# A change to a kernel

A Trainium2 kernel in Tile. Each change is traced through the code before it is run; then its result is given, and at the end why.

## The inputs

From the reference program:

~~~python
D_MODEL = 2048
BATCH = 1
SEQ = 512
DEPTH = 1
CHUNK = 64
Q_BLOCK = 128
HEAD_DIM = 128
N_HEADS = 4
BRANCH_W = N_HEADS * HEAD_DIM
N_BRANCH = 3
LEFT_CHUNKS = 8
BAND = (LEFT_CHUNKS + 1) * CHUNK
MAX_REL = 128
N_REL = 2 * MAX_REL + 1
QKVG_COLS = N_BRANCH * 4 * BRANCH_W
IN_COLS = QKVG_COLS + N_HEADS + N_BRANCH * D_MODEL
EPS = 1e-6
NEG = -1e30
kernel_name = "hybrid_fox_chunkrel_stickbreak_gated"
_drawn_inputs = setup_inputs
def setup_inputs(seed: int = 0) -> dict:
    key = jax.random.key(seed)
    ks = jax.random.split(key, 10)
    f32 = jnp.float32
    x = jax.random.normal(ks[0], (BATCH, SEQ, D_MODEL), f32)
    norm_g = 1.0 + 0.02 * jax.random.normal(ks[1], (DEPTH, D_MODEL), f32)
    w_in = jax.random.normal(ks[2], (DEPTH, D_MODEL, IN_COLS), f32) * D_MODEL ** -0.5
    b_f = 3.0 + 0.1 * jax.random.normal(ks[3], (DEPTH, N_HEADS), f32)
    b_gate = 0.02 * jax.random.normal(ks[4], (DEPTH, N_BRANCH * D_MODEL), f32)
    qk_norm_g = 1.0 + 0.02 * jax.random.normal(ks[5], (DEPTH, 4, HEAD_DIM), f32)
    rel_bias = 0.5 * jax.random.normal(ks[6], (DEPTH, N_HEADS, N_REL), f32)
    w_up = jax.random.normal(ks[7], (DEPTH, N_BRANCH, BRANCH_W, D_MODEL), f32) * BRANCH_W ** -0.5
    w_out = jax.random.normal(ks[8], (DEPTH, D_MODEL, D_MODEL), f32) * D_MODEL ** -0.5
    return {"x": x, "norm_g": norm_g, "w_in": w_in, "b_f": b_f, "b_gate": b_gate,
            "qk_norm_g": qk_norm_g, "rel_bias": rel_bias, "w_up": w_up, "w_out": w_out}
def setup_inputs(seed=0):
    import zlib
    import numpy as np
    out = dict(_drawn_inputs(seed))
    spreads = {}
    factors = {'norm_g': 7.098, 'b_f': 22.229, 'b_gate': 8.0, 'qk_norm_g': 8.0, 'rel_bias': 3.167}
    for name, (base, spread) in spreads.items():
        noise = np.random.default_rng([zlib.crc32(name.encode()), seed]).standard_normal(out[name].shape)
        drawn = base * np.exp(spread * noise) if base else spread * noise
        out[name] = __import__('jax').numpy.asarray(drawn.astype(out[name].dtype))
    for name, factor in factors.items():
        out[name] = (out[name] * factor).astype(out[name].dtype)
    return out
~~~

## The kernel

This version passes the check below. Parts that the changes do not touch are left out, as marked.

~~~python
import math
from contextlib import ExitStack
import concourse.bass as bass
import concourse.tile as tile
from concourse import mybir
from concourse._compat import with_exitstack
F32 = mybir.dt.float32
F32R = mybir.dt.float32r
BF16 = mybir.dt.bfloat16
AF = mybir.ActivationFunctionType
ALU = mybir.AluOpType
AX = mybir.AxisListType
P = 128
S = 512
D = 2048
HD = 128
NH = 4
W = 512
NB = 3
KT = D // P
QB = S // P
DT = D // P
UK = 8
NQ = 4
HS = S // 2
EPS = 1e-6
NEG = -1e30
SCALE = HD ** -0.5
LA = 2
A, B, C = 0, 1, 2
Q, K, V, G = 0, 1, 2, 3
PE, ACT, DVE, POOL = 0, 1, 2, 3
MARGIN = 0.25
class Event:
    def __init__(self, t=None):
        self.t = t
class Slots:
    def __init__(self, n, kept=0):
        self.free, self.kept = [0.0] * n, kept
class Task:
    def __init__(self, gen, slack, ready):
        self.gen, self.slack, self.ready = gen, slack, ready
        self.prev, self.fin = None, 0.0
        self.engine = self.cost = self.due = self.wait = None
class Flow:
    LATE = (0.3, 0.12, 0.12, 0.2)
    def __init__(self):
        self.clock = [0.0] * 4
        self.idle = [0.0] * 4
        self.now = self.fin = 0.0
        self.tasks = []
    def set(self, event):
        event.t = self.fin
    def give(self, slots, n=1):
        slots.free += [self.fin] * n
    def spawn(self, gen, slack, ready=None):
        task = Task(gen, slack, self.now if ready is None else ready)
        self.tasks.append(task)
        self.advance(task)
    def advance(self, task):
        while True:
            self.ready = task.ready
            w = task.wait
            if w is None:
                w = next(task.gen, None)
                if w is None:
                    self.tasks.remove(task)
                    task.engine = None
                    return
            task.wait = w
            if isinstance(w, Event):
                if w.t is None:
                    return
                task.ready = max(task.ready, w.t)
            elif callable(w):
                if not w():
                    return
            elif isinstance(w[0], Slots):
                slots, n = w
                if len(slots.free) < n + (slots.kept if task.slack > 1 else 0):
                    return
                slots.free.sort()
                task.ready = max(task.ready, slots.free[n - 1])
                del slots.free[:n]
            else:
                task.engine, task.cost = w[:2]
                if task.engine != task.prev:
                    task.ready = max(task.ready, task.fin)
                    if task.engine == PE:
                        task.ready += MARGIN
                task.due = w[2] if len(w) > 2 else task.ready + task.slack
                return
            task.wait = None
    def run(self):
        while self.tasks:
# ... lines 96 to 99 left out
            for t in self.tasks:
                if t.engine is not None:
                    key = (max(self.clock[t.engine], t.ready), t.due)
                    if best is None or key < best[0]:
                        best = key, t
            assert best is not None, [
                (t.gen.__qualname__.split(".")[-1], t.gen.gi_frame.f_lineno,
                 (len(t.wait[0].free), t.wait[1]) if isinstance(t.wait, tuple) else "event") for t in self.tasks]
            (start, _), t = best
# ... lines 109 to 117 left out
def mm_us(n, x=1):
    return x * max(0.115, n / 2400 + 0.0133)
def act_us(n, x=1):
    return x * (0.075 + 0.00095 * n)
def dve_us(n, x=1):
    return x * (0.1 + 0.00105 * n)
def pool_us(n, x=1):
    return x * (0.2 + 0.0022 * n)
@with_exitstack
def hybrid_kernel(
    ctx: ExitStack,
    tc: tile.TileContext,
    xT: bass.AP,
    xn: bass.AP,
# ... lines 132 to 138 left out
):
    nc = tc.nc
    PS = bass.MemoryType.PSUM
    cp = ctx.enter_context(tc.tile_pool(name="cp", bufs=1))
    xp = ctx.enter_context(tc.tile_pool(name="xp", bufs=NX))
    wp = ctx.enter_context(tc.tile_pool(name="wp", bufs=3))
    tp = ctx.enter_context(tc.tile_pool(name="tp", bufs=NT))
    sp = ctx.enter_context(tc.tile_pool(name="sp", bufs=8))
    dp = ctx.enter_context(tc.tile_pool(name="dp", bufs=1, space=bass.MemoryType.DRAM))
    pa = ctx.enter_context(tc.tile_pool(name="pa", bufs=4, space=PS))
    pt = ctx.enter_context(tc.tile_pool(name="pt", bufs=4, space=PS))
    uid = [0]
    def nm(s):
        uid[0] += 1
        return f"{s}_{uid[0]}"
    flow = Flow()
    spawn, set_, give = flow.spawn, flow.set, flow.give
    t2s, atts, raws, xps = Slots(NT, KEPT), Slots(4), Slots(NR), Slots(NX)
    accs = [Slots(2), Slots(1), Slots(1)]
    def t2(s, dt=F32):
        return tp.tile([P, S], dt, tag="t2", name=nm(s))
    def small(s):
        return sp.tile([P, 1], F32, tag="small", name=nm(s))
    def acc(i=0):
        return pa.tile([P, S], F32, tag=f"acc{i}", name=nm("acc"), bufs=1 if i else 2)
    def att():
        return pt.tile([P, S], F32, tag="att", name=nm("att"))
    def f(ap):
        return ap.bitcast(F32)
    def blk(i):
        return slice(i * P, (i + 1) * P)
    LH, RH = slice(0, HS), slice(HS, S)
    def two(ap):
        return ap.rearrange("p (h s) -> p h s", h=2)
    class Parts:
        def __init__(self, s, ev=None):
            self.t = xp.tile([P, 2, 2, HS], F32R, tag="x", name=nm(s))
            self.hi, self.lo = self.t[:, :, 0, :], self.t[:, :, 1, :]
            self.ev = ev or [Event(), Event()]
        def half(self, i):
            return self.t[:, i, 0, :], self.t[:, i, 1, :], self.ev[i]
        def both(self, i):
            return self.t[:, i, :, :], self.t[:, i, 0, :], self.ev[i]
    def pair_of(name, dt=F32R):
        return t2(name + "h", dt), t2(name + "l", dt)
    def split(hi, lo, src, n, ev=None, due=(), hi_ev=None):
        yield (ACT, act_us(n), *due)
        nc.scalar.activation(hi, src, AF.Copy)
        if hi_ev is not None:
            set_(hi_ev)
        yield (DVE, dve_us(n), *due)
        nc.vector.tensor_sub(lo, src, f(hi))
        if ev is not None:
            set_(ev)
    def minus(to, a, b):
        nc.vector.scalar_tensor_tensor(to, a, -1.0, b, op0=ALU.mult, op1=ALU.subtract)
    def mm3(ps, lh, ll, rh, rl, start, stop, more=False):
        nc.tensor.matmul(ps, lh, rh, start=start, stop=False, skip_group_check=more)
        nc.tensor.matmul(ps, lh, rl, start=False, stop=False, skip_group_check=more)
        nc.tensor.matmul(ps, ll, rh, start=False, stop=stop, skip_group_check=more)
    def mm(ps, w, x, start=False, stop=False, more=False):
        nc.tensor.matmul(ps, w, x, start=start, stop=stop, skip_group_check=more)
    line = [0.0, 0.0]
    def landing(ready, kb):
        line[0] = max(line[0], ready) + 0.5
        line[1] = max(line[1], line[0] + 1.0) + kb / 370.0
        return line[1] + 1.5
    def fetch(to, src, ready, kb):
        nc.sync.dma_start(to, src)
        return Event(landing(ready, kb))
    def add_up(to, src, ready, kb):
        nc.gpsimd.dma_start(to, src, accum_op=ALU.add)
        line[1] = max(line[1], ready + 1.0) + kb / 170.0
        return Event(line[1] + 2.5)
    def stored(slots, n, kb):
        slots.free += [landing(flow.fin, kb)] * n
    nc.scalar.preload_act_table_set("natural_log_exp_and_others")
    small_in = cp.tile([P, consts.shape[1]], F32, name="small_in")
    nc.scalar.dma_start(small_in, consts)
    gn = small_in[:, 0:KT]
    gqk = small_in[:, KT:KT + 4]
    bfc = small_in[:, KT + 4:KT + 5]
    bg = small_in[:, KT + 5:KT + 5 + NB * DT]
    wf = small_in[:, KT + 5 + NB * DT:].rearrange("p (k h) -> p k h", h=NH)
    epsc = cp.tile([P, 1], F32, name="epsc")
    nc.gpsimd.memset(epsc, EPS)
    nhepsc = cp.tile([P, 1], F32, name="nhepsc")
    nc.gpsimd.memset(nhepsc, -0.5 * EPS)
    tmpc = t2("tmpc")
    onef, zerof, nu_f = tmpc[:, blk(0)], tmpc[:, blk(1)], tmpc[:, blk(2)]
    nc.gpsimd.memset(onef, 1.0)
    nc.gpsimd.memset(zerof, 0.0)
    ones_r = cp.tile([P, P], F32R, name="ones_r")
    nc.vector.tensor_copy(ones_r, onef)
    identf = cp.tile([P, P], F32, name="identf")
    nc.gpsimd.affine_select(out=identf, in_=onef, pattern=[[1, P]], base=0, channel_multiplier=-1,
                            compare_op=ALU.is_equal, fill=0.0)
    identb = cp.tile([P, P], BF16, name="identb")
    nc.vector.tensor_copy(identb, identf)
    mska = cp.tile([P, P], BF16, name="mska")
    nc.gpsimd.affine_select(out=nu_f, in_=zerof, pattern=[[-1, P]], base=0, channel_multiplier=1,
                            compare_op=ALU.is_ge, fill=NEG)
    nc.vector.tensor_copy(mska, nu_f)
    mskc = cp.tile([P, P], F32, name="mskc")
    nc.gpsimd.affine_select(out=mskc, in_=zerof, pattern=[[-1, P]], base=0, channel_multiplier=1,
                            compare_op=ALU.is_gt, fill=NEG)
    gq = cp.tile([P, 4], F32, name="gq")
    nc.vector.tensor_copy(gq, gqk)
    for c in (0, 2):
        nc.vector.tensor_scalar_mul(gq[:, c:c + 1], gqk[:, c:c + 1], SCALE)
    t2s.free.pop()
    ctx.enter_context(tc.manual_schedule(engines={mybir.EngineType.PE, mybir.EngineType.Activation,
                                                  mybir.EngineType.DVE, mybir.EngineType.Pool,
                                                  mybir.EngineType.SP}))
    units = []
    side = {}
    cur = [0]
    def at(u, g):
        side.setdefault(u, []).append(g)
    class Unit:
        def __init__(self, mms, after=None, shape=(UK, P), srcs=()):
            self.shape, self.mms, self.after, self.srcs = list(shape), mms, after, srcs
            self.ready_hi, self.ready, self.there, self.raw = Event(), Event(), Event(), None
        def source_there(self):
            return self.there
        def source(self):
            return self.raw
        def split_done(self):
            give(raws)
    def raw_tile(shape=(UK, P)):
        return wp.tile([P] + list(shape), F32, tag="raw", name=nm("raw"), bufs=NR)
    def load_unit(u):
        if isinstance(u, Pair):
            if u is u.task.units[0]:
                yield from u.task.load()
            return
        for s in u.srcs:
            yield raws, 1
            t = raw_tile(u.shape)
            to = t
            if len(s.shape) > len(t.shape):
                to = t.rearrange("p (c k) m -> p c k m", c=s.shape[1])
            u.raw = t
            u.there.t = fetch(to, s, flow.ready, 4 * u.shape[0] * P * P // 1024).t
    def prep(u):
        n = u.shape[0] * P
        u.hi = wp.tile([P] + u.shape, F32R, tag="wh", name=nm("wh"), bufs=LA + 1)
        u.lo = wp.tile([P] + u.shape, F32R, tag="wl", name=nm("wl"), bufs=LA + 1)
        yield u.source_there()
        yield from split(u.hi, u.lo, u.source(), n, u.ready, hi_ev=u.ready_hi)
        u.split_done()
    raw_hi = [Event() for _ in range(KT)]
    raw_ev = [Event() for _ in range(KT)]
    scaled_ev = [Event() for _ in range(KT)]
    used_q = [Event() for _ in range(KT)]
    f_used = [Event() for _ in range(KT)]
    x1 = [Parts("x1", [raw_ev[k], Event()]) for k in range(UK)]
    x2 = [Parts("x2", [raw_ev[k + UK]] * 2) for k in range(UK)]
    xs = x1 + x2
    t23 = [None] * UK
    t4 = [None] * (UK // 2)
    xraw, x_in = [None] * KT, [Event() for _ in range(KT)]
    first_ps = att()
    atts.free.pop()
    nc.vector.memset(first_ps, 0.0)
    xps.free.clear()
    xnat, xns = [None] * UK, Slots(4)
    xps.free += [0.0] * 4
    n_in = [Event() for _ in range(NQ * QB)]
    ssq = cp.tile([P, QB, NQ], F32, name="ssq")
    def prep_x(kt):
        due = (5.0 + 2.9 * KORD.index(kt),)
        yield x_in[kt]
        x, g = xraw[kt], gn[:, kt:kt + 1]
        yield (ACT, act_us(S), *due)
        nc.scalar.activation(xs[kt].hi, two(x), AF.Copy, scale=g)
        set_(raw_hi[kt])
        yield (DVE, dve_us(S), *due)
        nc.vector.scalar_tensor_tensor(xs[kt].lo, two(x), g, f(xs[kt].hi), op0=ALU.mult, op1=ALU.subtract)
        set_(raw_ev[kt])
        yield (POOL, 0.8, *due)
        nc.gpsimd.tensor_scalar_mul(x, x, g)
        set_(scaled_ev[kt])
    def rsqrt(y, ps, n, tmp, size, done=None):
        t, w, v = tmp
        yield ACT, act_us(size)
        nc.scalar.activation(t, ps, AF.Ln, bias=epsc, scale=1.0 / n)
        yield ACT, act_us(size)
        nc.scalar.activation(v, ps, AF.Identity, bias=nhepsc, scale=-0.5 / n)
        if done is not None:
            done()
        yield ACT, act_us(size)
        nc.scalar.activation(t, t, AF.Exp, scale=-0.5)
        yield ACT, act_us(size)
        nc.scalar.activation(w, t, AF.Square)
        yield DVE, dve_us(size)
        nc.vector.tensor_mul(w, w, v)
        yield DVE, dve_us(size)
        nc.vector.scalar_tensor_tensor(y, w, 1.5, t, op0=ALU.add, op1=ALU.mult)
    rstd, rstd_ev = cp.tile([P, S], F32, name="rstd"), Event()
    def norm_x():
        for i in range(NQ * QB):
            yield n_in[i]
            yield ACT, 0.75, 16.0 + 1.5 * i
            x = xnat[i // 2][:, i % 2, :]
            nc.scalar.activation(x, x, AF.Square, accum_out=ssq[:, i // NQ, i % NQ:i % NQ + 1])
            if i % 2:
                give(xns)
        give(xps, 4)
        small_n = cp.tile([P, 5, QB], F32, name="small_n")
        y, m, tmp = small_n[:, 0, :], small_n[:, 1, :], [small_n[:, i, :] for i in range(2, 5)]
        yield DVE, 0.2
        nc.vector.tensor_reduce(m, ssq, axis=AX.X, op=ALU.add)
        yield from rsqrt(y, m, D, tmp, 4)
        yield t2s, 1
        dg = t2("dg")
        for b in range(QB):
            yield ACT, 0.3
            nc.scalar.activation(dg[:, blk(b)], identf, AF.Copy, scale=y[:, b:b + 1])
        yield atts, 1
        ps = att()
        yield PE, 0.9
        nc.tensor.matmul(ps, onef, dg, start=True, stop=True)
        give(t2s, 2)
        yield ACT, act_us(S)
        nc.scalar.activation(rstd, ps, AF.Copy)
        give(atts)
        set_(rstd_ev)
    def scaled(then):
        def go(c):
            yield rstd_ev
            yield POOL, pool_us(S)
            nc.gpsimd.tensor_mul(c, c, rstd)
            yield from then(c)
        return go
    def combos(k):
        due = (14.0 + 6.0 * k,)
        late = (16.0 + 6.0 * k,)
        yield f_used[k]
        yield f_used[k + UK]
        a, b = xraw[k], xraw[k + UK]
        q = dve_us(HS)
        yield (POOL, pool_us(HS), *due)
        nc.gpsimd.tensor_sub(a[:, LH], a[:, LH], a[:, RH])
        yield (POOL, pool_us(HS), *due)
        nc.gpsimd.tensor_sub(a[:, RH], b[:, RH], a[:, RH])
        yield (DVE, q, *due)
        minus(b[:, RH], b[:, RH], a[:, LH])
        yield (DVE, q, *due)
        minus(b[:, LH], b[:, RH], b[:, LH])
        yield used_q[k]
        h, lo, ev = x1[k].half(1)
        yield from split(h, lo, a[:, LH], HS, ev, due)
        yield xps, 1
        t23[k] = Parts("t23")
        h, lo, ev = t23[k].half(0)
        yield from split(h, lo, b[:, RH], HS, ev, late)
        h, lo, ev = t23[k].half(1)
        yield from split(h, lo, a[:, RH], HS, ev, late)
        give(t2s)
        if k % 2 == 0:
            t4[k // 2] = Parts("t4")
            set_(t4_ev[k // 2])
        yield t4_ev[k // 2]
        h, lo, ev = t4[k // 2].half(k % 2)
        yield from split(h, lo, b[:, LH], HS, ev, late)
        give(t2s)
    t4_ev = [Event() for _ in range(UK // 2)]
    def strassen_ops(x1, x2, t23, t4):
        def part(ts, i):
            return lambda k: ts[k] and ts[k].both(i)
        return {1: part(x1, 0), 2: part(x2, 0), 3: part(x2, 1), 5: part(x1, 1), 6: part(t23, 0), 7: part(t23, 1),
                4: lambda k: t4[k // 2] and t4[k // 2].both(k % 2)}
    def halves(c):
        return [w_col[c, 0], w_col[c, 1]]
    class Pair(Unit):
        def __init__(self, task, i):
            super().__init__(task.mms_of(i), task.after_of(i))
            self.task, self.p = task, task.order[i]
        def source_there(self):
            if self is self.task.units[0]:
                spawn(self.task.sums(), 3.0)
            return self.task.there[self.p]
        def source(self):
            return self.task.w[self.p]
        def split_done(self):
            if self.p in (3, 4, 7):
                give(raws)
    class PairTask:
        def __init__(self, src1, src2, ops, c1_done=None, c2r_done=None, c2_done=None, late=False, rest=None):
            self.src, self.ops, self.late, self.rest = (*src1, *src2), ops, late, rest
            self.done = {"c1": c1_done, "c2r": c2r_done, "c2": c2_done}
            self.order = (1, 5, 2, 3, 6, 7, 4) if late else (1, 2, 6, 5, 7, 3, 4)
            self.w, self.there, self.ps = {}, {p: Event() for p in range(1, 8)}, {}
            self.ev = {p: Event() for p in range(1, 8)}
            self.units = [Pair(self, i) for i in range(7)]
        def unit(self, p):
            return self.units[self.order.index(p)]
        def load(self):
            a11, a12, a21, a22 = self.src
            for p, srcs in ((5, (a21, a22)), (1, (a11,)), (2, (a12,)), (7, (a11, a21)), (4, (a22,))):
                yield raws, 1
                t = self.w[p] = raw_tile()
                ev = fetch(t, srcs[0], flow.ready, 512)
                if len(srcs) > 1:
                    spawn(self.added(p, srcs[1], ev), 1.0)
                else:
                    self.there[p].t = ev.t
            self.w[6], self.w[3] = self.w[1], self.w[2]
        def added(self, p, src, ev):
            yield ev
            yield POOL, 0.9
            self.there[p].t = add_up(self.w[p], src, flow.fin, 512).t
        def sums(self):
            w, there = self.w, self.there
            n = dve_us(UK * P)
            yield there[5]
            yield self.unit(1).ready
            yield DVE, n
            nc.vector.tensor_add(w[1], w[1], w[5])
            set_(there[6])
            spawn(self.free(5), 1.0)
            yield there[2]
            yield self.unit(2).ready
            yield DVE, n
            nc.vector.tensor_add(w[2], w[2], w[1])
            set_(there[3])
            spawn(self.free(6), 1.0)
        def free(self, p):
            yield self.unit(p).ready
            give(raws)
        def mms_of(self, i):
            p = self.order[i]
            bank = (0, 1, 2, 0, 0, 1, 2)[i] if self.late else {2: 1, 5: 2, 3: 2}.get(p, 0)
            onto = None if self.late else {6: 1, 7: 6, 4: 7, 3: 5}.get(p)
            more = onto is not None
            self.bank = getattr(self, "bank", {})
            self.bank[p] = bank
            def go(u):
# ... lines 478 to 480 left out
                else:
                    yield accs[bank], 1
                    self.ps[p] = acc(bank)
                for j in range(UK):
                    yield lambda: self.ops[p](j) is not None
                    r, _, ev = self.ops[p](j)
# ... lines 487 to 489 left out
                yield u.ready
                for j in range(UK):
                    yield PE, mm_us(HS)
                    mm(self.ps[p][:, LH], u.lo[:, j, :], self.ops[p](j)[1], stop=j == UK - 1, more=more)
            return go
        def after_of(self, i):
            p = self.order[i]
            ev = self.ev
            add = nc.vector.tensor_add
            a, v, h = (ACT, act_us(S)), (DVE, dve_us(S)), (DVE, dve_us(HS))
            def finished(name, c):
                if self.done[name] is not None:
                    spawn(self.done[name](c), 1.0, flow.fin)
            def new(name):
                yield t2s, 1
                setattr(self, name, t2(name))
            def fold(to, src):
                yield h
                if p in (4, 7):
                    minus(to, src[:, LH], src[:, RH])
                else:
                    add(to, src[:, LH], src[:, RH])
            def go():
                if i == 0 and self.rest is not None:
                    spawn(self.rest(self), 1.0)
                ps, bank = self.ps[p], accs[self.bank[p]]
                if p == 1:
                    yield from new("u")
                    yield a
                    nc.scalar.activation(self.u, ps, AF.Copy)
                    if self.late:
                        give(bank)
                elif p == 5:
                    yield from new("v")
                    yield a
                    nc.scalar.activation(self.v, ps, AF.Copy)
                    if self.late:
                        give(bank)
                elif p == 2:
                    yield ev[1]
                    if self.late:
                        yield from new("t")
                    t = self.t if self.late else self.u
                    yield v
                    add(t, self.u, ps)
                    give(bank)
                    yield from new("c1")
                    yield from fold(self.c1[:, LH], t)
                elif not self.late:
                    if p == 6:
                        yield ev[2]
                        yield a
                        nc.scalar.activation(self.u, ps, AF.Copy)
                    elif p == 7:
                        yield ev[5]
                        yield v
                        add(self.v, self.v, ps)
                        set_(ev[7])
                        yield from new("c2")
                        yield from fold(self.c2[:, RH], self.v)
                        give(t2s)
                        finished("c2r", self.c2[:, RH])
                    elif p == 3:
                        yield ev[6]
                        yield v
                        add(self.u, self.u, ps)
                        give(bank)
                        yield from fold(self.c1[:, RH], self.u)
                        give(t2s)
                        finished("c1", self.c1)
                    else:
                        yield lambda: hasattr(self, "c2")
                        c = self.c2[:, LH]
                        yield ACT, act_us(HS)
                        nc.scalar.activation(c, ps[:, RH], AF.Copy, scale=-1.0)
                        yield h
                        nc.vector.tensor_sub(c, c, ps[:, LH])
                        give(bank)
                        finished("c2", self.c2)
# ... lines 569 to 574 left out
                elif p == 6:
# ... lines 576 to 578 left out
                    give(bank)
                    set_(ev[6])
                    yield ev[3]
                    yield v
                    add(self.t, self.t, self.u)
                    yield from fold(self.c1[:, RH], self.t)
                    give(t2s)
                    finished("c1", self.c1)
                elif p == 7:
# ... lines 588 to 590 left out
                    give(bank)
                    set_(ev[7])
                    yield v
                    add(self.v, self.v, self.u)
                    yield from new("c2")
                    yield from fold(self.c2[:, RH], self.v)
                    give(t2s)
                    finished("c2r", self.c2[:, RH])
                else:
                    yield ev[7]
# ... lines 601 to 603 left out
                    give(bank)
                    yield from fold(self.c2[:, LH], self.u)
                    give(t2s)
                    finished("c2", self.c2)
                if ev[p].t is None:
                    set_(ev[p])
            return go
    gl = {}
    yd = {}
    f_ev, f2_ev = Event(), Event()
    fd, fd2 = dp.tile([4, NH, S], F32, name="fd"), dp.tile([NH, S], F32, name="fd2")
    def forget_bias():
        T = S // 32
        lf = cp.tile([P, 4 * T], F32, name="lf")
        v, u, s, p = (lf[:, i * T:(i + 1) * T] for i in range(4))
        yield f_ev
        nc.sync.dma_start(lf.rearrange("p (g t) -> p g t", g=4), fd.rearrange("g h (c t) -> (h c) g t", t=T))
        yield Event(f_ev.t + 6.0)
        q = 0.15
        yield DVE, 3 * q
# ... lines 624 to 626 left out
        yield DVE, q
        nc.vector.scalar_tensor_tensor(u, v, -1.0, v, op0=ALU.mult, op1=ALU.min)
        yield ACT, q
        nc.scalar.activation(u, u, AF.Exp)
# ... lines 631 to 636 left out
        for k in range(7, 0, -1):
            yield DVE, q
            nc.vector.scalar_tensor_tensor(p, p, 1.0 / (2 * k + 1), u, op0=ALU.add, op1=ALU.mult)
        yield DVE, 4 * q
        nc.vector.scalar_tensor_tensor(p, p, 1.0, s, op0=ALU.add, op1=ALU.mult)
        nc.vector.tensor_scalar_mul(p, p, 2.0)
        nc.vector.tensor_scalar(v, v, -1.0, 0.0, op0=ALU.mult, op1=ALU.max)
        nc.vector.tensor_add(v, v, p)
        nc.sync.dma_start(fd2.rearrange("h (c t) -> (h c) t", t=T), v)
        f2_ev.t = flow.fin + 3.0
    def tri(name, dt=F32):
        t = [t2(name, dt) for _ in range(3)]
        return [t[0], t[1][:, :S - P], t[2][:, :S - 2 * P], t[1][:, S - P:]]
    heads = []
    class Head:
        def __init__(self, n, h, last=False):
            self.n, self.h, self.last = n, h, last
            self.prev = heads[-1] if heads else None
            heads.append(self)
            self.hl = [None] * QB
            self.c, self.ev, self.count = {}, {}, {}
        def event(self, *key):
            return self.ev.setdefault(key, Event())
        def nth(self, key, n):
            self.count[key] = self.count.get(key, 0) + 1
            return self.count[key] == n
        def got(self, r):
            def go(c):
                self.c[r] = c
                set_(self.event(r))
                return
                yield
            return go
        def normed(self, r):
# ... lines 671 to 676 left out
            hi, lo = pair_of("sq")
            yield from split(hi, lo, sq, S)
            give(t2s)
            yield atts, 1
# ... lines 681 to 690 left out
            yield DVE, dve_us(S)
            nc.vector.scalar_tensor_tensor(rs, rs, gq[:, i:i + 1], c, op0=ALU.mult, op1=ALU.mult)
            give(t2s)
            yield t2s, 2
            self.c[r] = pair_of("qk")
            yield from split(*self.c[r], rs, S, self.event("p", r))
            give(t2s)
        def plain(self, r):
            yield self.event(r)
            yield from self.turn()
            c = self.c[r]
            yield t2s, 2
            self.c[r] = pair_of("qk")
            yield from split(*self.c[r], c, S, self.event("p", r))
            give(t2s)
        def parts_of(self, j):
            if j < 3:
                yield t2s, 2
                h, lo = pair_of("a")
                self.hl[j] = [t[:, :S - j * P] for t in (h, lo)]
                if j == 1:
                    self.hl[3] = [t[:, S - P:] for t in (h, lo)]
                set_(self.event("hl", j))
            else:
                yield self.event("hl", 1)
        def soft_start(self):
# ... lines 717 to 719 left out
            if n == A:
# ... lines 721 to 725 left out
                nc.vector.tensor_tensor_scan(b, b, b, 0.0, op0=ALU.add, op1=ALU.max)
                set_(self.event("b"))
            else:
                self.bias = t2("tb")
# ... lines 730 to 732 left out
                nc.vector.memset(self.bias[0:64, S - 64:], NEG)
                set_(self.event("b"))
            self.p = tri("p")[::-1]
        def soft_scores(self, i):
# ... lines 737 to 763 left out
            nc.scalar.activation(p, p, AF.Copy, scale=sm)
            set_(self.event("s", i))
        def soft_trans(self, j):
            for i in range(QB):
# ... lines 768 to 774 left out
            if self.nth("t", QB):
                give(t2s, 3)
            yield from split(*self.hl[j], ps[:, j * P:], S - j * P, self.event("a", j))
            give(atts)
        def turn(self):
            if self.prev is not None:
                for j in range(3):
                    yield self.prev.event("hl", j)
        def stick_start(self):
            yield from self.turn()
            yield t2s, 3
            self.p = tri("p")[::-1]
            set_(self.event("room"))
        def stick_scores(self, i):
            m = (i + 1) * P
# ... lines 790 to 806 left out
            yield DVE, dve_us(m)
            nc.vector.scalar_tensor_tensor(t, z, -1.0, z, op0=ALU.mult, op1=ALU.min)
            yield ACT, act_us(m)
            nc.scalar.activation(t, t, AF.Exp)
# ... lines 811 to 821 left out
            nc.scalar.activation(z, z, AF.Exp)
            set_(self.event("s", i))
        def v_trans(self):
            yield self.event(V)
# ... lines 826 to 834 left out
            self.v = pair_of("v")
            yield from split(*self.v, ps, S, self.event("v"))
            give(atts)
        def silu(self):
# ... lines 839 to 849 left out
            yield v
            nc.vector.scalar_tensor_tensor(y, g, 0.0, y, op0=ALU.min, op1=ALU.subtract)
            yield a
            nc.scalar.activation(y, y, AF.Exp)
            yield v
            nc.vector.tensor_mul(y, y, g)
            give(t2s)
            set_(self.event("g"))
        def av(self):
            yield self.event("v")
# ... lines 860 to 874 left out
            give(atts)
            set_(self.event("y"))
            if not self.last:
                yd[self.n, self.h] = dp.tile([P, S], F32, name=nm("yd"))
# ... lines 879 to 893 left out
    def col(n, r, h):
        return halves((n * 4 + r) * NH + h)
    def gate_col(n, d):
        return halves(NB * 4 * NH + n * DT + d)
    ops = strassen_ops(x1, x2, t23, t4)
    gates = [(n, d) for n in range(NB) for d in range(0, DT, 2)]
    def spill(n, d, c):
        gl[n, d] = dp.tile([P, S], F32, name=nm("gl"))
        nc.sync.dma_start(gl[n, d], c)
        stored(t2s, 1, 256)
    def gate_units(late=False):
        n, d = gates.pop(0)
        def keep(i):
            def go(c):
                spill(n, d + i, c)
                return
                yield
            return go
        units.extend(PairTask(gate_col(n, d), gate_col(n, d + 1), ops, scaled(keep(0)), None, scaled(keep(1)),
                              late).units)
    def first_quad(head):
        ps = {}
        def mms(kts):
            def go(u):
                at = KORD.index(kts[0])
                if at == 0:
                    for r in (Q, K, V, G):
                        pool = atts if r in (V, G) else accs[0]
                        yield pool, 1
                        ps[r] = att() if r in (V, G) else acc()
                for part in range(3):
                    if part == 2:
                        yield u.ready
                    for j, kt in enumerate(kts):
                        yield (raw_hi[kt], raw_ev[kt], raw_ev[kt])[part]
                        yield PE, mm_us(S, 4)
                        x = xs[kt].lo if part == 1 else xs[kt].hi
                        for r in (Q, K, V, G):
                            w = u.lo if part == 2 else u.hi
                            mm(two(ps[r]), w[:, 4 * j + r, :], x, at + j + part == 0, at + j + part == KT + 1)
                        if part == 2:
                            set_(used_q[kt])
                at += len(kts)
                if at % 4 == 0:
                    four = KORD[at - 4:at]
                    for kt in four:
                        yield scaled_ev[kt]
                    yield PE, 1.0
                    for j, kt in enumerate(four):
                        nc.tensor.matmul(first_ps[32 * j:32 * j + NH, :], wf[:, kt, :], xraw[kt],
                                         start=at == 4, stop=at == KT, tile_position=(0, 32 * j))
                    for kt in four:
                        set_(f_used[kt])
            return go
        def take(r):
            def go():
                yield t2s, 1
                yield rstd_ev
                yield DVE, dve_us(S)
                c = t2("c")
                nc.vector.tensor_mul(c, ps[r], rstd)
                give(atts if r in (V, G) else accs[0])
                head.c[r] = c
                set_(head.event(r))
            return go
        def take_f():
            yield t2s, 1
            yield rstd_ev
            yield DVE, dve_us(S)
            v = t2("f")
            nc.vector.tensor_mul(v, first_ps, rstd)
            give(atts)
            for j in range(4):
                nc.sync.dma_start(fd[j], v[32 * j:32 * j + NH, :])
            stored(t2s, 1, 16)
            f_ev.t = flow.fin + 3.0
        def after():
            for r in (Q, K, V, G):
                spawn(take(r)(), 1.0, flow.fin)
            spawn(take_f(), 1.0, flow.fin)
            return
            yield
        parts = [[0], [1]] + [[k, k + 1] for k in range(2, KT, 2)]
        src = [w_first[k[0]:k[-1] + 1].rearrange("k p (r m) -> p k r m", r=4) for k in parts]
        return [Unit(mms([KORD[i] for i in k]), after if k[-1] == KT - 1 else None, shape=(4 * len(k), P), srcs=[s])
                for k, s in zip(parts, src)]
    def schedule(head, a, b):
        for (d, g), base in [(g, a) for g in head.stages()[0]] + [(g, b) for g in head.stages()[1]]:
            at(base + d, g)
    def first_head(n, h):
        hd = Head(n, h)
        units.extend(first_quad(hd))
        at(OFF["fb"], forget_bias)
        gate_units(late=True)
        gate_units()
        schedule(hd, OFF["a0"], OFF["b0"])
    def head(n, h, last=False):
        hd = Head(n, h, last)
        u0 = len(units)
        units.extend(PairTask(col(n, Q, h), col(n, K, h), ops, scaled(hd.got(Q)), None, scaled(hd.got(K))).units)
        if not last:
            gate_units()
        units.extend(PairTask(col(n, V, h), col(n, G, h), ops, scaled(hd.got(V)), None, scaled(hd.got(G))).units)
        gate_units()
        if last:
            gate_units()
        schedule(hd, u0 + 7, u0 + 21)
        return hd
    first_head(C, 0)
    for n, h in [(C, 1), (C, 2), (C, 3)] + [(n, h) for n in (B, A) for h in range(NH)]:
        last_head = head(n, h, (n, h) == (A, NH - 1))
    ys = [None] * 12
    y_ev = [Event() for _ in range(NB * NH)]
    end = len(units) - 1
    def freed(slots, n, event=None):
        def go():
            slots.free += [flow.fin] * n
            if event is not None:
                set_(event)
            return
            yield
        return go
    for u, n in ((end - 2, UK), (end - 1, UK), (end, UK), (end + 1, UK // 2)):
        at(u, freed(xps, n))
    def split_y(i):
        def go():
            n, h = (C, B, A)[i // NH], i % NH
            if (n, h) == (A, NH - 1):
                yield last_head.event("y")
                t = last_head.y
# ... lines 1024 to 1028 left out
            ys[i] = Parts("y", [y_ev[i]] * 2)
            yield from split(ys[i].hi, ys[i].lo, two(t), S, y_ev[i])
            give(t2s)
        return go
    for i in range(NB * NH):
        at(end - 4 + i // 3, split_y(i))
    sig, sig_ev = {}, {(n, d): Event() for n in range(NB) for d in range(DT)}
    def gates_of(d):
        evs = []
# ... lines 1038 to 1042 left out
        for n, ev in zip((C, B, A), evs):
# ... lines 1044 to 1046 left out
            nc.scalar.activation(g, g, AF.Sigmoid, bias=bg[:, n * DT + d:n * DT + d + 1])
            set_(sig_ev[n, d])
    def up_units(d):
        pss, m, evs = [None] * NB, [None], [Event() for _ in range(NB)]
        def mms(i):
            def go(u):
                ks = range(6 * i, 6 * i + 6)
                for b in range(NB):
                    own = [k for k in ks if k // NH == b]
                    for part in range(2):
                        if part:
                            yield u.ready
                        for k in own:
                            j = k - 6 * i
                            if k % NH == 0 and part == 0:
                                yield (atts if b else accs[0]), 1
                                pss[b] = att() if b else acc()
# ... lines 1064 to 1066 left out
                            if part == 0:
                                mm(ps, u.hi[:, j, :], ys[k].hi, k % NH == 0)
                                mm(ps, u.hi[:, j, :], ys[k].lo)
                            else:
                                mm(ps, u.lo[:, j, :], ys[k].hi, stop=k % NH == NH - 1)
                                if k % NH == NH - 1:
                                    spawn(taken(b), 3.0, flow.fin)
            return go
        def taken(b):
# ... lines 1076 to 1083 left out
            else:
# ... lines 1085 to 1087 left out
                give(t2s)
            set_(evs[b])
            if b == NB - 1:
                if d < UK:
                    kept_m[d] = m[0]
                    spawn(merged_a(d, m[0]), 5.0, flow.fin)
                else:
                    spawn(merged_b(d - UK, m[0]), 4.0, flow.fin)
        return [Unit(mms(i), shape=(6, P), srcs=[w_up[d, i]]) for i in range(2)]
    m1, m2, m23, m4 = [None] * UK, [None] * UK, [None] * UK, [None] * (UK // 2)
    m4_ev = [Event() for _ in range(UK // 2)]
    kept_m, m1_ev, mus, up_done = {}, [Event() for _ in range(UK)], {}, Event()
    def merged_a(k, a):
        yield DVE, dve_us(HS)
        nc.vector.tensor_sub(a[:, RH], a[:, LH], a[:, RH])
        yield xps, 1
        m1[k] = Parts("m1", [m1_ev[k]] * 2)
        yield from split(m1[k].hi, m1[k].lo, two(a), S, m1_ev[k])
    def merged_b(k, b):
        a = kept_m[k]
# ... lines 1108 to 1110 left out
        if k % 2 == 0:
            yield t2s, 1
            mus[k // 2] = t2("mu")
        u = mus[k // 2][:, RH if k % 2 else LH]
        q = DVE, dve_us(HS)
        yield xps, 1
        ev = Event()
        m2[k] = Parts("m2", [ev, ev])
        yield from split(m2[k].hi, m2[k].lo, two(b), S, ev)
        yield q
        minus(t[:, LH], b[:, RH], a[:, RH])
        yield q
        minus(t[:, RH], t[:, LH], a[:, LH])
        give(t2s)
        yield q
        minus(u, t[:, LH], b[:, LH])
        give(t2s)
        yield up_done
        yield xps, 1
        due = up_done.t + 0.3 * k
        ev = Event()
        m23[k] = Parts("m23", [ev, ev])
        yield from split(m23[k].hi, m23[k].lo, two(t), S, ev, (due + 7.0,))
        give(t2s)
        if k % 2 == 0:
            yield xps, 1
            m4[k // 2] = Parts("m4")
            set_(m4_ev[k // 2])
        yield m4_ev[k // 2]
        h, lo, ev = m4[k // 2].half(k % 2)
        yield from split(h, lo, u, HS, ev, (due + 14.0,))
        if k % 2:
            give(t2s)
    for k in range(UK):
        for d in (k, k + UK):
            at(len(units) - 3, lambda d=d: gates_of(d))
            units.extend(up_units(d))
    at(len(units), freed(xps, 12, up_done))
    mops = strassen_ops(m1, m2, m23, m4)
    def out_pair(e):
        evs = [Event(), Event()]
        r = [None, None]
        def rest(task):
            yield t2s, 2
            for i in range(2):
                r[i] = t2("xr")
                ev = fetch(r[i], xT[e + i], flow.now, 256)
                evs[i].t = ev.t
        def c1_done(c):
            yield evs[0]
            yield DVE, dve_us(S)
            nc.vector.tensor_add(c, c, r[0])
            give(t2s)
            nc.scalar.dma_start(out[e], c)
            stored(t2s, 1, 256)
        def c2r_done(c):
            yield evs[1]
            yield DVE, dve_us(HS)
            nc.vector.tensor_add(c, c, r[1][:, RH])
            nc.scalar.dma_start(out[e + 1][:, RH], c)
        def c2_done(c):
            yield evs[1]
            yield DVE, dve_us(HS)
            nc.vector.tensor_add(c[:, LH], c[:, LH], r[1][:, LH])
            give(t2s)
            nc.scalar.dma_start(out[e + 1][:, LH], c[:, LH])
            stored(t2s, 1, 128)
        late = e == 0
        src = [[w_out[e + i, 0], w_out[e + i, 1]] for i in range(2)]
        return PairTask(*src, mops, c1_done, c2r_done, c2_done, late, rest).units
    for e in range(0, DT, 2):
        units.extend(out_pair(e))
    def loads():
        def x(kt):
            yield t2s, 1
            xraw[kt] = t2("x")
            x_in[kt].t = fetch(xraw[kt], xT[kt], 0.0, 256).t
        def n(i):
            if i % 2 == 0:
                yield xns, 1
                xnat[i // 2] = xp.tile([P, 2, S], F32, tag="x", name=nm("xn"))
            n_in[i].t = fetch(xnat[i // 2][:, i % 2, :], xn[i // NQ, i % NQ], 0.0, 256).t
# ... lines 1193 to 1206 left out
    def stream():
        for i, u in enumerate(units):
            cur[0] = i
            for g in side.pop(i, ()):
                spawn(g(), 5.0, flow.fin)
            for j in range(LA + 1) if i == 0 else (i + LA,):
                if j < len(units):
                    spawn(prep(units[j]), 2.5, flow.fin)
            yield u.ready_hi
            yield from u.mms(u)
            if u.after is not None:
                spawn(u.after(), 0.0, flow.fin)
    line[0] = 0.8
    flow.fin = 5.0
    spawn(loads(), 0.0, 0.0)
    for kt in range(KT):
        spawn(prep_x(kt), 5.0)
    spawn(norm_x(), 5.0)
# ... lines 1225 to 1229 left out
NT = 21
KEPT = 1
NX = 28
NR = 6
NQ_U = 9
KORD = [i // 2 + UK * (i % 2) for i in range(KT)]
OFF = dict(cs=3, ct=12, s=11, t=17, v=1, av=8, s1=8, t1=13, v1=0, av1=3, fb=31, a0=16, b0=29)
_OUT = (DT, P, S)
def kernel(**inputs):
# ... lines 1239 to 1262 left out
    args = [nc.dram_tensor(f"in_{k}", v.shape, mybir.dt.from_np(v.dtype), kind="ExternalInput").ap()
            for k, v in arrays.items()]
    args.append(nc.dram_tensor("out_0", _OUT, F32, kind="ExternalOutput").ap())
# ... lines 1266 to 1271 left out
~~~

## The check

Each version is built for the chip and then run in the instruction-level simulator with its race detector on. The run must end, and the outputs must be finite and agree with the reference within bounds. A version can fail by a data race, a semaphore race, a deadlock, NaN or inf, wrong values, a read of memory that it has not written, or a refusal by the build. The simulator fills memory that was never written with NaN and refuses most reads of bytes that still belong to an earlier tile. Tile gives a tile its slot at its first write; tiles of one tag take their slots in the order in which the code first writes them, while other ready work may be reordered; a deadlock over slots is found when the kernel is built.

## Change 1, to the kernel above

~~~diff
--- before.py
+++ after.py
@@ -246,6 +246,9 @@
     nc.vector.tensor_copy(gq, gqk)
     for c in (0, 2):
         nc.vector.tensor_scalar_mul(gq[:, c:c + 1], gqk[:, c:c + 1], SCALE)
+    nc.vector.tensor_tensor(wf, wf, gn.unsqueeze(2).to_broadcast([P, KT, NH]), op=ALU.mult)
+    ngn = cp.tile([P, KT], F32, name="ngn")
+    nc.vector.tensor_scalar_mul(ngn, gn, -1.0)
     t2s.free.pop()
     ctx.enter_context(tc.manual_schedule(engines={mybir.EngineType.PE, mybir.EngineType.Activation,
                                                   mybir.EngineType.DVE, mybir.EngineType.Pool,
@@ -289,7 +292,6 @@
         u.split_done()
     raw_hi = [Event() for _ in range(KT)]
     raw_ev = [Event() for _ in range(KT)]
-    scaled_ev = [Event() for _ in range(KT)]
     used_q = [Event() for _ in range(KT)]
     f_used = [Event() for _ in range(KT)]
     x1 = [Parts("x1", [raw_ev[k], Event()]) for k in range(UK)]
@@ -316,9 +318,6 @@
         yield (DVE, dve_us(S), *due)
         nc.vector.scalar_tensor_tensor(xs[kt].lo, two(x), g, f(xs[kt].hi), op0=ALU.mult, op1=ALU.subtract)
         set_(raw_ev[kt])
-        yield (POOL, 0.8, *due)
-        nc.gpsimd.tensor_scalar_mul(x, x, g)
-        set_(scaled_ev[kt])
     def rsqrt(y, ps, n, tmp, size, done=None):
         t, w, v = tmp
         yield ACT, act_us(size)
@@ -377,25 +376,31 @@
         yield f_used[k]
         yield f_used[k + UK]
         a, b = xraw[k], xraw[k + UK]
+        ga, nga = gn[:, k:k + 1], ngn[:, k:k + 1]
+        gb, ngb = gn[:, k + UK:k + UK + 1], ngn[:, k + UK:k + UK + 1]
         q = dve_us(HS)
+        def mul_sub(eng, to, x, by, y):
+            eng.scalar_tensor_tensor(to, x, by, y, op0=ALU.mult, op1=ALU.subtract)
+        yield (POOL, 0.5, *due)
+        nc.gpsimd.tensor_scalar_mul(a[:, RH], a[:, RH], ga)
+        yield (DVE, q, *due)
+        mul_sub(nc.vector, b[:, RH], b[:, RH], gb, a[:, RH])
         yield (POOL, pool_us(HS), *due)
-        nc.gpsimd.tensor_sub(a[:, LH], a[:, LH], a[:, RH])
-        yield (POOL, pool_us(HS), *due)
-        nc.gpsimd.tensor_sub(a[:, RH], b[:, RH], a[:, RH])
+        mul_sub(nc.gpsimd, a[:, RH], a[:, LH], ga, a[:, RH])
         yield (DVE, q, *due)
-        minus(b[:, RH], b[:, RH], a[:, LH])
+        mul_sub(nc.vector, a[:, LH], a[:, LH], nga, b[:, RH])
         yield (DVE, q, *due)
-        minus(b[:, LH], b[:, RH], b[:, LH])
+        mul_sub(nc.vector, b[:, LH], b[:, LH], ngb, a[:, LH])
         yield used_q[k]
         h, lo, ev = x1[k].half(1)
-        yield from split(h, lo, a[:, LH], HS, ev, due)
+        yield from split(h, lo, a[:, RH], HS, ev, due)
         yield xps, 1
         t23[k] = Parts("t23")
         h, lo, ev = t23[k].half(0)
+        yield from split(h, lo, a[:, LH], HS, ev, late)
+        give(t2s)
+        h, lo, ev = t23[k].half(1)
         yield from split(h, lo, b[:, RH], HS, ev, late)
-        h, lo, ev = t23[k].half(1)
-        yield from split(h, lo, a[:, RH], HS, ev, late)
-        give(t2s)
         if k % 2 == 0:
             t4[k // 2] = Parts("t4")
             set_(t4_ev[k // 2])
@@ -936,8 +941,6 @@
                 at += len(kts)
                 if at % 4 == 0:
                     four = KORD[at - 4:at]
-                    for kt in four:
-                        yield scaled_ev[kt]
                     yield PE, 1.0
                     for j, kt in enumerate(four):
                         nc.tensor.matmul(first_ps[32 * j:32 * j + NH, :], wf[:, kt, :], xraw[kt],
~~~

### Trace

1. The diff, hunk by hunk.
 - Setup: the `wf` columns of `small_in` are multiplied in place by `gn`, broadcast over NH. A new `cp` tile `ngn` [128,16] F32 holds -gn.
 - The list `scaled_ev` is removed.
 - `prep_x`: the Pool in-place scaling of `xraw[kt]` and its event are removed.
 - `combos`: five new operations on the halves of a and b, with scalars `ga, nga, gb, ngb`, one `scalar_tensor_tensor` on Pool. The splits read other halves, and `give(t2s)` for a comes one split earlier.
 - `first_quad`: the waits on `scaled_ev` go, so the forget matmul reads unscaled `xraw` against scaled `wf`.

2. Setup shapes. `small_in` has KT+4+1+NB*DT+KT*NH = 16+4+1+48+64 = 133 columns. `gn` is columns 0:16. `wf` is columns 69:133, viewed [128,16,4]. `gn.unsqueeze(2).to_broadcast([P, KT, NH])` gives [128,16,4] with step 0 in the last dimension. Output element (p,k,h) is wf*gn[p,k]. Output and first input are the same elements in the same order, and the second input is disjoint from them. Both SBUF inputs start at partition 0, so the Trainium skill's Vector-engine warning about two inputs in different quadrants does not apply.

3. Who writes these bytes first? `nc.scalar.dma_start(small_in, consts)` fills all 133 columns earlier in program order, and tracked dependencies order the DVE read after that DMA. The first `wf` matmul is traced much later, in `first_quad`. `ngn` is written whole, 16 columns, before any `combos` runs. `gn` itself stays unscaled, as `prep_x` needs.

4. Is there room for `ngn`? Per partition in bytes: xp 28*4096 = 114688; tp 21*2048 = 43008; wh and wl 2*3*4096 = 24576; raw 6*4096 = 24576. These give 206848. Printed cp tiles, padded to 32: small_in 544, epsc 32, nhepsc 32, ones_r 512, identf 512, identb 256, mska 256, mskc 512, gq 32, ssq 64, rstd 2048, small_n 96, lf 256, which is 5152. `sp` with one tag adds 8*32 = 256 if its tile is used. The sum is 212256, and `ngn` adds 64 for 212320. The usable space is about 212,800 bytes, so about 500 bytes remain. The omitted lines could hold a further small tile, but the printed total fits.

5. Algebra of the old `combos`, with AL, AR, BL, BR the scaled halves. `minus(to,a,b)` yields -a-b. Old results:
 - a[LH] = AL-AR, used for x1 half 1.
 - b[RH] = -BR-AL+AR, used for t23 half 0.
 - a[RH] = BR-AR, used for t23 half 1.
 - b[LH] = -b[RH]-BL = BR+AL-AR-BL, used for t4.

6. New order.
 - a[RH] = AR.
 - b[RH] = bR*gb-AR = BR-AR.
 - a[RH] = aL*ga-AR = AL-AR, with raw aL still intact.
 - a[LH] = -AL-(BR-AR) = AR-AL-BR.
 - b[LH] = -BL-a[LH] = AL-AR+BR-BL.

 New splits: x1 half 1 takes a[RH] = AL-AR; t23 half 0 takes a[LH] = AR-AL-BR; t23 half 1 takes b[RH] = BR-AR; t4 takes b[LH]. All four equal the old values. No input is overwritten before its last use: AR is consumed by b[RH] and then by the very operation that replaces it.

7. Scalar indices. k=0: `ga` is gn column 0, `gb` column 8. k=3: 3 and 11. k=7: 7 and 15. `xraw[k+UK]` is tile k+8, so each scale belongs to its tile. The `ngn` slices use the same columns.

8. Does an in-place write in `combos` reach `xraw` before `prep_x` has read it raw? The removed event used to sit behind both reads. `combos` waits for `f_used[k]` and `f_used[k + UK]`, which are set after the forget matmuls. Those follow the part loop, where part 1 yields `raw_ev[kt]` for the unit's own kts, and `raw_ev` is set after the hi and lo operations. First group: units [0],[1],[2,3] give at = 1,2,4, so KORD[0:4] = 0,8,1,9 have all passed `raw_ev`. Middle: at=8 covers 2,10,3,11. Last: at=16 covers 6,14,7,15. The reads are therefore traced before the overwrites, and dependency tracking orders completion.

9. Does the matmul see x before it is loaded? `raw_hi` is set only after `yield x_in[kt]`, and the ACT read follows the fetch. The matmul is a tracked reader of the same DMA's bytes. F: sum over p,k of (wf*g)*x equals the old wf*(g*x), differing only in fp32 rounding. `start=at == 4` and `stop=at == KT` are unchanged, as are the four row groups of `first_ps`.

10. Cross-engine order inside `combos`. Pool writes a[RH]; DVE reads it into b[RH]; Pool overwrites a[RH], which must wait for that DVE read; DVE overwrites a[LH], which Pool has just read. All are accesses to tiles through one tracked pool, and the generator traces them in this order. The task scheduler also holds an engine change until the previous operation's `fin`. The two Pool operations stay within the same partitions, so the Trainium skill's warning about different Q7 cores does not arise.

11. Slot accounting. Old: a is released after the split of a[RH], b after t4. New: a is released after a[RH] and then a[LH] have been split, and only b is read afterwards. Two gives per k remain, 16 in all for 16 `xraw` tiles. The slot of a comes back earlier, and no later line of this generator touches it. `xps` requests are unchanged.

12. x1 half 1 is overwritten after `used_q[k]`, as before. That is set once the lo-weight matmuls of kt are traced; the earlier parts precede them.

13. Waits that go with removals: every printed setter and waiter of `scaled_ev` is deleted. Lines inside `mms_of`, `loads` and the end of the kernel are not shown and are not judged. Removing Pool work alters the model's order, but it emits only tasks whose events and slots exist, so a circular wait in the emitted order is unlikely; if tasks were left waiting on each other for slots, the `assert best is not None` in `run` would stop the build.

14. Is `nc.gpsimd.scalar_tensor_tensor` with a [P,1] scalar legal? All operands are fp32 in SBUF, two tensor inputs plus a pointer scalar, none in PSUM. The Trainium skill does not say whether this opcode is accepted on Pool; it says only that Pool runs two-input elementwise work more slowly. `eng.scalar_tensor_tensor` on DVE has a printed precedent, on Pool none. This stays the open risk.

15. Weighing: the values match, orders are held by `f_used` behind `raw_ev`, space fits by about 500 bytes, and slot counts balance. The riskiest new access is the in-place overwrite of raw `xraw` in `combos`, closed by `yield f_used[k]` following the part loop's `raw_ev`. The remaining doubt is a build refusal of the Pool instruction. The forecast is a pass.

Verdict before the run: it passes the check (chance of passing: 77 in 100).

### Result

The version was refused by the build.

~~~text
ValueError: I-310: Engine Pool is invalid for TensorScalarPtr instruction. Must be DVE. A scalar_tensor_tensor runs only on the Vector engine (DVE), and the compiler refuses the program. Use nc.vector.scalar_tensor_tensor
  line 117, in run: self.advance(t)
  line 65, in advance: w = next(task.gen, None)
  line 389, in combos: mul_sub(nc.gpsimd, a[:, RH], a[:, LH], ga, a[:, RH])
  line 383, in mul_sub: eng.scalar_tensor_tensor(to, x, by, y, op0=ALU.mult, op1=ALU.subtract)
~~~

## Trying a fix

Step 14 left this open: the build refuses I-310, a `scalar_tensor_tensor` on Pool, at line 389, through the call in line 383. The change moved a Pool subtraction to that opcode. Both the call and its `yield` need DVE; the Pool `tensor_scalar_mul` has an accepted precedent in `prep_x`.

~~~diff
--- before.py
+++ after.py
@@ -386,6 +386,6 @@
         yield (DVE, q, *due)
         mul_sub(nc.vector, b[:, RH], b[:, RH], gb, a[:, RH])
-        yield (POOL, pool_us(HS), *due)
-        mul_sub(nc.gpsimd, a[:, RH], a[:, LH], ga, a[:, RH])
+        yield (DVE, q, *due)
+        mul_sub(nc.vector, a[:, RH], a[:, LH], ga, a[:, RH])
         yield (DVE, q, *due)
         mul_sub(nc.vector, a[:, LH], a[:, LH], nga, b[:, RH])
~~~

The refused opcode now runs on DVE, like the other three `mul_sub` calls, with the same operands, so the algebra of step 6 stands. Output over the second input was already accepted in `minus(b[:, LH], b[:, RH], b[:, LH])`. No tile or slot is added. The modelled order of tasks shifts, and a fault later in the build could have been hidden by the refusal; both seem unlikely. Chance of passing: 87 in 100.

The patched version passed the check.

The pass confirms that the combination of halves is accepted and right on DVE, with no race or deadlock in the simulator; the patched version was not run on a chip. The patch cures the fault for the check: the refused instruction is no longer issued. It moves one operation from Pool to DVE, and leaves the helper's `eng` with `nc.vector` at every call.

## Why change 1 failed

The rule that decides the case comes from the build's message: a `scalar_tensor_tensor` belongs to the Vector engine alone. Before the change these lines kept to it by division: Pool received plain `tensor_sub` calls, and the fused combinations went through `minus`, which names `nc.vector` itself. A helper that takes the engine as an argument removed that protection.

On a chip. The build refuses this version, so no program exists and nothing reaches a chip.

The trace in hindsight. Step 14 reached the right place and left it open; step 15 still forecast a pass. The printed code held a strong hint, though no proof: every printed `scalar_tensor_tensor` of the kernel before the change, in `prep_x`, `minus`, `rsqrt`, `forget_bias`, `normed`, `stick_scores` and `silu`, goes to `nc.vector`. Of the four combinations in the old `combos`, the two on Pool were plain `tensor_sub`, and the two through `minus` stood on DVE.

Step 10 dismissed the core-to-core hazard because the operations "stay within the same partitions". For these full-height tiles that is right, since each core keeps the same 16 partitions. Steps 5, 6 and 11 hold on a recount, and the pass of the patched version, which keeps their algebra and slot counts, agrees with them. The sum of step 4 also recounts to 212320 bytes, about 500 below the usable space of about 212,800; the lines left out are not in it.

To carry over. When a change moves a fused operation such as `scalar_tensor_tensor` to Pool, or passes the engine into a helper, check each call's opcode against that engine. A `scalar_tensor_tensor` on Pool is refused by the build, even if the arithmetic and ordering are right. For another opcode, the lack of a precedent on that engine in the kernel is a doubt to settle, not a proof of refusal.
